# A change to a kernel

A Trainium2 kernel in Tile. Each change is traced through the code before it is run; then its result is given, and at the end why.

## The inputs

From the reference program:

~~~python
D_MODEL = 1024
BATCH = 1
SEQ = 256
DEPTH = 1
N_HEADS_A = 8
HEAD_DIM = 64
N_KV_GROUPS = 2
Q_PER_GROUP = N_HEADS_A // N_KV_GROUPS
D_ATTN = N_HEADS_A * HEAD_DIM
D_KV = N_KV_GROUPS * HEAD_DIM
CMP_BLOCK = 32
CMP_STRIDE = 16
CMP_HIDDEN = 256
SLC_BLOCK = 64
N_SELECT = 16
N_LOCAL = 2
WINDOW = 512
Q_CHUNK = 128
ATTN_SCALE = HEAD_DIM ** -0.5
NEG = -1e30
FORCE_SCORE = 1e4
D_RNN = D_MODEL
N_RNN_BLOCKS = 16
RNN_BLOCK = D_RNN // N_RNN_BLOCKS
CONV_WIDTH = 4
LRU_C = 8.0
D_FF = 4 * D_MODEL
EPS = 1e-6
IN_SIZES = (D_ATTN, D_KV, D_KV, D_KV, D_KV, D_KV, D_KV, N_HEADS_A * 3, D_RNN, D_RNN, D_MODEL, D_MODEL)
IN_SPLITS = tuple(int(v) for v in np.cumsum(IN_SIZES)[:-1])
D_IN = int(sum(IN_SIZES))
NA_HEADS = 8
NB_HEADS = 8
NB_KV_HEADS = 2
GRID_W = 64
NA_KH_MAX = 8
NA_KW = 16
WIN = 128
BLOCK = 128
ROPE_THETA = 10000.0
D_FF_2 = 2816
WIDTH_A = NA_HEADS * HEAD_DIM
WIDTH_BQ = NB_HEADS * HEAD_DIM
WIDTH_BKV = NB_KV_HEADS * HEAD_DIM
_drawn_inputs = setup_inputs
def setup_inputs(seed=0):
    out = dict(first_inputs(seed))
    for name, value in second_inputs(seed + 1).items():
        if name != "x":
            out[name + "_2"] = value
    return out
def setup_inputs(seed=0):
    import zlib
    import numpy as np
    out = dict(_drawn_inputs(seed))
    spreads = {}
    factors = {'norm1_w': 6.506,
     'cmp_pos_k': 8.0,
     'cmp_pos_v': 3.28,
     'conv_b': 3.733,
     'lru_b_a': 8.0,
     'lru_b_i': 8.0,
     'norm2_w': 2.992,
     'ffn1_norm_2': 6.591,
     'mix_norm_2': 8.0,
     'na_rpb_2': 6.469,
     'sink_logit_2': 8.0,
     'ffn2_norm_2': 7.382,
     'final_norm_2': 2.737}
    for name, (base, spread) in spreads.items():
        noise = np.random.default_rng([zlib.crc32(name.encode()), seed]).standard_normal(out[name].shape)
        drawn = base * np.exp(spread * noise) if base else spread * noise
        out[name] = __import__('jax').numpy.asarray(drawn.astype(out[name].dtype))
    for name, factor in factors.items():
        out[name] = (out[name] * factor).astype(out[name].dtype)
    return out
~~~

## The kernel

This version passes the check below. Parts that the changes do not touch are left out, as marked.

~~~python
import numpy as np
import concourse.bacc as bacc
import concourse.bass as bass
import concourse.tile as tile
from concourse import mybir
from concourse.bass_utils import run_bass_kernel_spmd
F32 = mybir.dt.float32
F32R = mybir.dt.float32r
AF = mybir.ActivationFunctionType
ALU = mybir.AluOpType
AX = mybir.AxisListType
P = 128
T = 256
# ... lines 14 to 21 left out
class Plan:
# ... lines 23 to 26 left out
    def add(self, key, name, rows, cols):
# ... lines 28 to 56 left out
def _constants():
# ... lines 58 to 60 left out
    causal = np.zeros((P, 384))
# ... lines 62 to 71 left out
    band = np.abs(q[:, :, None] - np.arange(T)[None, None, :]) <= 128
# ... lines 73 to 100 left out
def _vectors(a):
    parts = [_cols(a["norm1_w"][0])]
# ... lines 103 to 106 left out
    first = np.ascontiguousarray(np.concatenate(parts, 1))
    parts = []
# ... lines 109 to 129 left out
class Prog:
    def __init__(self, nc, tc, ctx_pools, d, dbg=None):
        self.nc, self.tc, self.d, self.dbg = nc, tc, d, dbg
        self.pools = ctx_pools
# ... lines 134 to 137 left out
        for key, name, rows, cols in blocks:
            self.plan.add(key, name, rows, cols)
        self.steps.append((fn, [b[0] for b in blocks]))
# ... lines 141 to 194 left out
    def table(self, group, **kw):
        ins = self.nc.scalar.activation(**kw)
        if not self.groups or self.groups[-1][0] != group:
            self.groups.append((group, []))
        if len(self.groups) > 1:
            for before in self.groups[-2][1]:
                self.behind(ins, before)
        self.groups[-1][1].append(ins)
        return ins
    def ps(self, tag, name):
        return self.pools[tag].tile([P, 512], F32, tag=tag, name=name)
    def big(self, name, dt=F32, shape=(P, 8, T)):
        return self.pools["big"].tile(list(shape), dt, tag="big", name=name)
    def tmp(self, name, dt=F32, n=512, tag="tmp"):
        return self.pools["tmp"].tile([P, n], dt, tag=tag, name=name)
    def small(self, shape, name, dt=F32):
        return self.pools["sm"].tile(list(shape), dt, tag="sm" + str(int(np.prod(shape[1:]))), name=name)
    def mm3(self, out, wh, wl, xh, xl, start, stop, wside=True):
# ... lines 213 to 217 left out
        for r, (a, b) in enumerate(seq):
            mm(out, a, b, start=start and r == 0, stop=stop and r == 2, skip_group_check=True)
    def split2(self, hi, lo, src, scale=1.0):
        nc = self.nc
        if isinstance(scale, float) and scale == 1.0:
            nc.scalar.activation(out=hi, in_=src, func=AF.Copy)
            nc.vector.tensor_tensor(out=lo, in0=src, in1=hi.bitcast(F32), op=ALU.subtract)
        else:
            nc.scalar.activation(out=hi, in_=src, func=AF.Copy, scale=scale)
            nc.vector.scalar_tensor_tensor(out=lo, in0=src, scalar=scale, in1=hi.bitcast(F32), op0=ALU.mult, op1=ALU.subtract)
    def fm(self, tag, name, nk, npair, x, evac, rows=None, cols=None, lead=2, hold=2, after=None, pool="g"):
# ... lines 229 to 231 left out
        def part(p, k0, k1):
            blocks = [((tag, k, n), name, rows(k), cols(n)) for k in range(k0, k1) for n in (2 * p, 2 * p + 1)]
            def fn():
                if k0 == 0:
                    st[p] = self.ps(pool, f"{tag}_{p}")
                b = st[p]
                for k in range(k0, k1):
# ... lines 239 to 242 left out
                if k1 == nk:
# ... lines 244 to 262 left out
def build(nc, tc, d, out, es, dbg=None):
    pools = {}
    def pool(name, bufs, space=None):
        kw = {"space": space} if space is not None else {}
        pools[name] = es.enter_context(tc.tile_pool(name=name, bufs=bufs, **kw))
    pool("raw", 3)
    pool("whi", 5)
    pool("wlo", 5)
# ... lines 271 to 276 stand in the diff
    PS = bass.MemoryType.PSUM
    pool("g", 3, PS)
    pool("s", 2, PS)
    pool("t", 2, PS)
    pool("o", 1, PS)
    G = Prog(nc, tc, pools, d, dbg)
    one = pools["one"]
    V = {}
    S = {}
    def keep(name, shape, dt=F32):
        t = one.tile(list(shape), dt, tag=name, name=name)
        S[name] = t
        return t
# ... lines 290 to 292 left out
    def constants(key, names):
        n = sum(CONST[k].shape[1] for k in names)
        t = one.tile([P, n], F32, tag="cst", name=key)
        o = 0
        for k in names:
            w = CONST[k].shape[1]
            S[k] = t[:, o:o + w]
            o += w
        return nc.sync.dma_start(out=t, in_=d[key])
    def both(name, shape, n=None):
# ... lines 303 to 309 stand in the diff
            nc.tensor.matmul(hb, hot[:, :P], hot, start=True, stop=True)
        warm = G.small((P, 1), "warm")
        nc.vector.memset(warm, 1.0)
        nc.scalar.activation(out=warm, in_=warm, func=AF.Sigmoid)
        ones = keep("ones", (P, 2))
        nc.vector.memset(ones, 1.0)
        nc.vector.memset(keep("mhalf", (P, 2)), -0.5)
        res = G.big("res")
        S["res"] = res
        vec = keep("vec", (P, NVEC))
# ... lines 320 to 326 left out
        vec2 = keep("vec2", (P, NVEC2))
# ... lines 328 to 334 left out
        S["u0h"], S["u0l"] = G.big("u0h", F32R), G.big("u0l", F32R)
        for k in range(8):
            G.split2(S["u0h"][:, k, :], S["u0l"][:, k, :], res[:, k, :], V["norm1"][:, k:k + 1])
    def rstd_of(ss, name, n=2, add=EPS):
        v = G.small((P, n), "v_" + name)
        nc.vector.tensor_scalar(out=v, in0=ss, scalar1=1.0 / D, scalar2=add, op0=ALU.mult, op1=ALU.add)
        r = G.small((P, n), "rs_" + name)
        nc.gpsimd.tensor_tensor(out=r, in0=v, in1=S["mhalf"][:, :n], op=ALU.pow)
# ... lines 343 to 349 stand in the diff
        if scale is None:
            nc.scalar.activation(out=dst, in_=src, func=AF.Square)
        else:
            for k in range(2):
                nc.scalar.activation(out=dst[:, k * T:(k + 1) * T], in_=src[:, k * T:(k + 1) * T], func=AF.Square,
                                     scale=scale[:, k:k + 1])
        if p:
            nc.vector.tensor_tensor(out=S[key], in0=S[key], in1=dst, op=ALU.add)
    def sumsq_cols(keys):
        b = G.ps("t", "ssq_" + keys[0])
        v = b[:, :len(keys) * 4].rearrange("p (a i c) -> p a i c", a=len(keys), i=2)
        for a, key in enumerate(keys):
            nc.vector.tensor_tensor(out=S[key][:, :T], in0=S[key][:, :T], in1=S[key][:, T:], op=ALU.add)
            for i in range(2):
                nc.tensor.matmul(v[:, a, i, :], S[key][:, i * P:(i + 1) * P], S["ones"], start=True, stop=True)
        return v
    def bcast(col, name):
        b = G.ps("t", "bc_" + name)
        for i in range(2):
            nc.tensor.transpose(b[:, i * P:(i + 1) * P], col[:, i:i + 1].to_broadcast([P, P]), S["ident"])
        r = one.tile([P, T], F32, tag="rb_" + name[:1], name="rb_" + name)
        nc.scalar.activation(out=r, in_=b[:, :T], func=AF.Copy)
# ... lines 372 to 374 left out
    def pair(t, p):
        return t[:, 2 * p:2 * p + 2, :]
    def v2(b):
        return b.rearrange("p (k t) -> p k t", k=2)
    def norm_in(key, wkey, acc):
        def nxt(p):
            if p == 0:
                S[key + "h"] = G.big(key + "h", F32R)
                S[key + "l"] = G.big(key + "l", F32R)
            for k in (2 * p, 2 * p + 1):
                G.split2(S[key + "h"][:, k, :], S[key + "l"][:, k, :], S["res"][:, k, :], V[wkey][:, k:k + 1])
            sumsq_acc(acc, p, pair(S["res"], p).rearrange("p k t -> p (k t)"))
# ... lines 387 to 390 left out
    def norm_chain(v, name):
        ss = G.small((P, 2), "ssc" + name)
# ... lines 393 to 395 left out
        S["rb" + name] = bcast(r, name)
    G.step(setup)
    xu = lambda k: (S["u0h"][:, k, :], S["u0l"][:, k, :])
    def norm0():
        G.split_to(5)
        G.load_to(4)
# ... lines 402 to 408 stand in the diff
            if p:
                nc.vector.tensor_tensor(out=S["acc1"], in0=S["acc1"], in1=sq, op=ALU.add)
        norm_fin("acc1", "A")
    def ev_kcvc(p, b):
        S["kcvc"] = b
    def kcvc_fin():
        b = S["kcvc"]
        kv = G.tmp("kv_sb")
        nc.vector.tensor_tensor(out=v2(kv), in0=v2(b), in1=two(S["rbA"]), op=ALU.mult)
        S["cmpA"] = G.big("cmpA", shape=(P, 4, 512))
        src = S["cmpA"][:, 0:2, :].rearrange("p g (k t) -> p g k t", k=2)
        S["cmp_src"] = src
        kv3 = kv.rearrange("p (k t) -> p k t", k=2)
# ... lines 422 to 441 stand in the diff
        G.behind(nc.sync.dma_start(out=S["vec2"], in_=d["vec2"]), G.raw_ins[6])
# ... lines 443 to 448 stand in the diff
        gts = keep("gates", (P, 2, 24))
        hc = G.small((P, 2), "halfcol")
        nc.vector.tensor_scalar(out=hc, in0=S["colA"], scalar1=0.5, scalar2=None, op0=ALU.mult)
        banks = [G.ps("g", f"vg{i}") for i in range(2)]
        for k in range(8):
            wh, wl = G.wt(("vg", k))
            for i in range(2):
                sl = slice(i * P, (i + 1) * P)
                G.mm3(banks[i][:, :280], wh, wl, S["u0h"][:, k, sl], S["u0l"][:, k, sl], k == 0, k == 7, wside=False)
        for i in range(2):
            for br in range(2):
                h, l = (S[key][:, i, br].rearrange("p (u c) -> p u c", u=3)[:, 0:3:2, :] for key in ("vh", "vl"))
                src = banks[i][:, br * P:(br + 1) * P].rearrange("p (g c) -> p g c", g=2)
# ... lines 462 to 467 stand in the diff
        G.plan.close()
    def cmp_x():
        t = G.big("cmpB", F32R, (P, 2, 16, 64))
        S["cxs"] = t
        for kv in range(2):
            h, l = (t[:, kv, :, 32 * a:32 * a + 32].rearrange("p j (g n) -> p g j n", g=2) for a in range(2))
            src = S["cmp_src"][:, :, kv, :].rearrange("p g (n j e) -> p g j n e", n=16, j=8)[:, :, :, :, 0]
            for a in range(2):
                sl = slice(8 * a, 8 * a + 8)
                for g in range(2):
                    G.split2(h[:, g, sl, 0:15], l[:, g, sl, 0:15], src[:, g, :, a:a + 15])
            pos = V["pos"][:, kv, None, :, None].to_broadcast([P, 2, 16, 1])
            G.split2(h[:, :, :, 15:16], l[:, :, :, 15:16], pos)
    def cmp_w1(q):
        kv, j0 = q // 4, 4 * (q % 4)
        def fn():
            if q == 0:
                S["cmph"] = G.ps("t", "cmph")
            b = S["cmph"][:, kv * T:(kv + 1) * T]
            for j in range(j0, j0 + 4):
                w = G.wt(("cw1", kv, j))
                for r in range(2):
                    nc.tensor.matmul(b[:64, :], S["cxs"][:, kv, j, :], w[r], start=j == 0 and r == 0, stop=j == 15 and r == 1,
                                     skip_group_check=True)
            if q == 7:
                hs = G.tmp("cmp_hs")
# ... lines 494 to 496 left out
    def cmp_hT():
        b = G.ps("t", "cmphT")
# ... lines 499 to 503 left out
        hid = keep("cmp_hid", (P, 2, 2, 32))
        b3 = b[:, 0:128].rearrange("p (a c) -> p a c", a=4)
        nc.vector.tensor_copy(hid.rearrange("p a b c -> p (a b) c"), b3)
        pos = S["cmp_hid"].rearrange("p a b c -> p (a b) c")[:, :, 15:16]
        h3 = hid.rearrange("p a b (g n) -> p (a b) g n", g=2)
        for g in range(2):
            nc.vector.tensor_tensor(out=h3[:, :, g, 0:15], in0=h3[:, :, g, 0:15], in1=pos.to_broadcast([P, 4, 15]), op=ALU.add)
    def cmp_fin():
        hid = S["cmp_hid"]
        u = G.tmp("cmp_u")[:, 0:128].rearrange("p (a b c) -> p a b c", a=2, b=2)
        nc.vector.scalar_tensor_tensor(out=u, in0=hid, scalar=0.044715, in1=hid, op0=ALU.mult, op1=ALU.mult)
        nc.vector.scalar_tensor_tensor(out=u, in0=u, scalar=1.0, in1=hid, op0=ALU.add, op1=ALU.mult)
        nc.scalar.activation(out=u, in_=u, func=AF.Tanh, scale=float(np.sqrt(2.0 / np.pi)))
        nc.vector.scalar_tensor_tensor(out=hid, in0=u, scalar=1.0, in1=hid, op0=ALU.add, op1=ALU.mult)
    def cmp_w2():
        hid = S["cmp_hid"]
        rep = G.tmp("cmp_rep")[:, :256].rearrange("p (h r c) -> p h r c", h=2, r=4)
        nc.vector.tensor_copy(rep, hid[:, 1, :, None, :].to_broadcast([P, 2, 4, 32]))
        b = G.ps("t", "cmpo")
        for ht in range(2):
            nc.tensor.matmul(b[:, 0:32], V["w2k"][:, ht, :], hid[:, 0, ht, :], start=ht == 0, stop=ht == 1)
# ... lines 525 to 533 stand in the diff
        t = one.tile([P, 1536], F32R, tag="side", name="vc_parts")
        S["vch"], S["vcl"] = t[:, 0:512], t[:, 512:1024]
        G.split2(S["vch"], S["vcl"], vc, 0.5)
    def gate_cols(j=None):
        g5 = S["gates"].rearrange("p i (s j b) -> p i s j b", s=2, j=4)
        return g5
    def cmp_attn():
# ... lines 541 to 552 stand in the diff
        nc.vector.tensor_tensor(out=t3, in0=t3, in1=mx[:, :, None].to_broadcast([P, 16, 16]), op=ALU.subtract)
        G.table("exp", out=t, in_=t, func=AF.Exp)
        nc.vector.tensor_tensor(out=t, in0=t, in1=S["cmp_ok"], op=ALU.mult)
        sm = G.small((P, 16), "cmpsum")
        nc.vector.tensor_reduce(out=sm, in_=t3, axis=AX.X, op=ALU.add)
        nc.vector.tensor_scalar(out=sm, in0=sm, scalar1=1e-20, scalar2=None, op0=ALU.max)
        rc = G.small((P, 16), "cmprc")
        nc.vector.reciprocal(rc, sm)
        f = G.small((P, 16), "cmpf")
        for i in range(2):
            nc.vector.tensor_tensor(out=f[:, 8 * i:8 * i + 8].rearrange("p (j s) -> p j s", j=4),
                                    in0=rc[:, 8 * i:8 * i + 8].rearrange("p (j s) -> p j s", j=4),
                                    in1=S["gates"][:, i, :].rearrange("p (s j b) -> p j s b", s=2, j=4)[:, :, :, 0], op=ALU.mult)
        nc.vector.tensor_tensor(out=t3, in0=t3, in1=f[:, :, None].to_broadcast([P, 16, 16]), op=ALU.mult)
        pt = G.ps("t", "cmppt")
# ... lines 568 to 585 stand in the diff
            o = slice(i * T, i * T + T)
            for s in range(2):
                nc.tensor.matmul(bs[s][:, o], q(s, i), kh(s), start=True, stop=False, skip_group_check=True)
# ... lines 589 to 637 stand in the diff
            res.append((h, l))
        return res
    def pv(o, pts, v, causal, start, stop):
        for kb in range(2):
            c0, c1 = (0, T) if kb == 0 else (T, 384 if causal else 512)
            q0 = P if (causal and kb) else 0
            for s in range(2):
# ... lines 645 to 674 stand in the diff
            nc.tensor.matmul(o, a[:, j * P:(j + 1) * P], x, start=False, stop=False, skip_group_check=True)
    def nsa_pv(br, j):
        vs = (S["vh"], S["vl"])
        if br == 0 and j % 2 == 0:
            S["o1"] = G.ps("o", f"o1_{j}")
# ... lines 680 to 686 stand in the diff
        pr = keep("rp", (P, 4, 8))
        cc, ta, tb, tc_ = (pr[:, i, :] for i in range(4))
        nc.gpsimd.tensor_scalar(out=ta, in0=V["lam"], scalar1=-1.0, scalar2=None, op0=ALU.mult)
        nc.vector.tensor_tensor(out=tb, in0=ta, in1=V["lam"], op=ALU.min)
        G.table("sigmoid", out=tc_, in_=tb, func=AF.Sigmoid, scale=-1.0)
        G.table("sigmoid", out=tb, in_=tb, func=AF.Sigmoid)
        nc.vector.reciprocal(tc_, tc_)
        nc.gpsimd.tensor_tensor(out=tb, in0=tb, in1=tc_, op=ALU.mult)
        w = G.small((P, 8), "sp_w")
        z = G.small((P, 8), "sp_z")
        z2 = G.small((P, 8), "sp_z2")
        nc.gpsimd.tensor_scalar(out=w, in0=tb, scalar1=2.0, scalar2=None, op0=ALU.add)
# ... lines 699 to 702 left out
        for k in (17, 15, 13, 11, 9, 7, 5, 3, 1):
            nc.gpsimd.tensor_scalar(out=w, in0=w, scalar1=1.0 / k, scalar2=None, op0=ALU.add)
# ... lines 705 to 707 left out
        nc.gpsimd.tensor_tensor(out=cc, in0=w, in1=ta, op=ALU.add)
        S["cc"] = cc
    def ev_xr(p, b):
        if p == 0:
            S["xc"] = G.big("xc")
        xc = S["xc"]
        t2 = G.tmp(f"xr{p}")
        nc.vector.tensor_tensor(out=v2(t2), in0=v2(b), in1=two(S["rbA"]), op=ALU.mult)
        x2 = v2(t2)
        for tt in range(2):
            t = 2 * p + tt
            nc.scalar.activation(out=xc[:, t, :], in_=x2[:, tt, :], func=AF.Identity, scale=V["conv3"][:, t:t + 1],
                                 bias=V["conv_b"][:, t:t + 1])
            for s in range(1, 4):
                nc.vector.scalar_tensor_tensor(out=xc[:, t, s:], in0=x2[:, tt, :T - s], scalar=V[f"conv{3 - s}"][:, t:t + 1],
                                               in1=xc[:, t, s:], op0=ALU.mult, op1=ALU.add)
        if p == 0:
            S["xch"], S["xcl"] = G.big("xc_hi", F32R), G.big("xc_lo", F32R)
        G.split2(pair(S["xch"], p), pair(S["xcl"], p), pair(xc, p))
    def lru(p):
        def fn():
            if p == 0:
                S["ra"], S["rt"] = G.big("ra"), G.big("rt")
            for t in (2 * p, 2 * p + 1):
                b = G.ps("s", f"lru{t}")
# ... lines 733 to 735 left out
                G.table("sigmoid", out=S["ra"][:, t, :], in_=b[:, :T], func=AF.Sigmoid, bias=V["b_a"][:, t:t + 1])
                ig = G.tmp(f"ig{t}")
                G.table("sigmoid", out=ig[:, :T], in_=b[:, T:], func=AF.Sigmoid, bias=V["b_i"][:, t:t + 1])
                nc.scalar.activation(out=S["rt"][:, t, :], in_=S["ra"][:, t, :], func=AF.Tanh, scale=S["cc"][:, t:t + 1])
# ... lines 740 to 742 left out
    def ev_gr(p, b):
        if p == 0:
            S["rg"] = G.big("rg")
        nc.vector.tensor_tensor(out=pair(S["rg"], p), in0=v2(b), in1=two(S["rbA"]), op=ALU.mult)
    def rnn_exp():
        for p in range(4):
            for t in (2 * p, 2 * p + 1):
                G.table("exp", out=S["ra"][:, t, :], in_=S["ra"][:, t, :], func=AF.Exp, scale=S["cc"][:, t:t + 1])
            sq = G.tmp(f"asq{p}")
            nc.scalar.activation(out=v2(sq), in_=pair(S["ra"], p), func=AF.Square)
            nc.vector.scalar_tensor_tensor(out=pair(S["rt"], p), in0=v2(sq), scalar=1.0, in1=pair(S["rt"], p), op0=ALU.add,
                                           op1=ALU.mult)
    def rnn_sqrt():
        for h in range(2):
            sl = slice(4 * h, 4 * h + 4)
            G.table("sqrt", out=S["rt"][:, sl, :], in_=S["rt"][:, sl, :], func=AF.Sqrt, scale=-1.0)
    def rnn_bt():
        for p in range(4):
            nc.vector.tensor_tensor(out=pair(S["xc"], p), in0=pair(S["xc"], p), in1=pair(S["rt"], p), op=ALU.mult)
    def rnn_gelu():
        for h in range(2):
            sl = slice(4 * h, 4 * h + 4)
            G.table("gelu", out=S["rg"][:, sl, :], in_=S["rg"][:, sl, :], func=AF.Gelu_apprx_tanh)
    def rnn_scan(p):
        sl = slice(2 * p, 2 * p + 2)
        if p == 0:
            S["rnh"] = G.big("rnn_hi", F32R)
            S["rnl"] = G.big("rnn_lo", F32R)
        for t in (2 * p, 2 * p + 1):
            nc.vector.tensor_tensor_scan(S["xc"][:, t, :], S["ra"][:, t, :], S["xc"][:, t, :], 0.0, ALU.mult, ALU.add)
        nc.vector.tensor_tensor(out=S["rg"][:, sl, :], in0=S["xc"][:, sl, :], in1=S["rg"][:, sl, :], op=ALU.mult)
        G.split2(S["rnh"][:, sl, :], S["rnl"][:, sl, :], S["rg"][:, sl, :])
    def ev_tanh(key):
        def ev(p, b):
            if p == 0:
                S[key] = G.big(key)
            t = pair(S[key], p)
# ... lines 780 to 794 stand in the diff
        G.step(lambda: nsa_T(br, j))
        if br:
            G.step(lambda: nsa_cmp_pv(j))
        G.step(lambda: nsa_pv(br, j))
        if br:
            G.step(lambda: nsa_out(j))
    def fm1(tag, cols, p, ev, pool="g"):
# ... lines 802 to 804 left out
        def fn():
            b = G.ps(pool, f"{tag}{p}")
# ... lines 807 to 813 left out
    ga, gb = ev_tanh("tga"), ev_tanh("tgb")
# ... lines 815 to 818 left out
    def merge(tag, wa, wb, ka, kb, xa, xb, rows_a, rows_b):
        done = []
        def mm(p, sfx, nk, x, key):
            b = G.ps("g", f"{tag}{sfx}{p}")
# ... lines 823 to 827 left out
            t = pair(S[key], p)
            nc.vector.scalar_tensor_tensor(out=t, in0=t, scalar=1.0, in1=v2(b), op0=ALU.add, op1=ALU.mult)
        def fin(p):
            if tag + "h" not in S:
                S[tag + "h"] = G.big(tag + "h", F32R)
                S[tag + "l"] = G.big(tag + "l", F32R)
            t = pair(S["tga"], p)
            nc.vector.tensor_tensor(out=t, in0=t, in1=pair(S["tgb"], p), op=ALU.add)
            G.split2(pair(S[tag + "h"], p), pair(S[tag + "l"], p), t)
        def branch(p, sfx):
            w, nk, x, rows = ((wa, ka, xa, rows_a), (wb, kb, xb, rows_b))[sfx == "b"]
# ... lines 839 to 842 left out
            done.append(p)
        return branch
    m1 = merge("m1", "w_up_attn", "w_up_rnn", 4, 8, lambda k: (S["aoh"][:, k, :], S["aol"][:, k, :]),
               lambda k: (S["rnh"][:, k, :], S["rnl"][:, k, :]), paired, plain)
    PARTS_1 = {
# ... lines 848 to 850 left out
        "xr": lambda p: fm1("xr", 1304, p, ev_xr), "ga": lambda p: fm1("ga", 3352, p, ga), "gr": lambda p: fm1("gr", 2328, p, ev_gr),
        "gb": lambda p: fm1("gb", 4376, p, gb), "cw": cmp_w1, "lru": lru, "scan": lambda p: G.step(lambda: rnn_scan(p)),
        "ma": lambda p: m1(p, "a"), "mb": lambda p: m1(p, "b"), "at": lambda n: [take() for _ in range(n)]}
    STEPS_1 = {"norm": norm0, "kv_fin": kcvc_fin, "cst": set_consts, "prep": rnn_prep, "cmp_x": cmp_x, "cmp_hT": cmp_hT, "cmp_fin": cmp_fin, "cmp_w2": cmp_w2, "cmp_attn": cmp_attn,
               "exp": rnn_exp, "sqrt": rnn_sqrt, "bt": rnn_bt, "gelu": rnn_gelu}
# ... lines 856 to 884 left out
        def part(p, k0, k1, post=None):
# ... lines 886 to 938 left out
        def part(p, k0, k1, side, post=None):
# ... lines 940 to 1018 left out
    def ev_ka(p, b):
# ... lines 1020 to 1026 left out
        put_k(lambda s: S["kah"][:, s, 2 * p:2 * p + 2, :], S["kal"][p], v2(t))
    def rope_tile(name, b, scale):
        t = G.tmp("rt" + name)[:, :T]
        nc.scalar.activation(out=t, in_=b, func=AF.Copy, scale=scale)
        rb = G.ps("t", "rot" + name)
        nc.tensor.matmul(rb[:, :T], S["rot"], t, start=True, stop=True)
        u = G.tmp("ru" + name)[:, :T]
        nc.vector.tensor_tensor(out=u, in0=rb[:, :T], in1=S["cossin"][:, 1, :], op=ALU.mult)
        nc.vector.tensor_tensor(out=t, in0=t, in1=S["cossin"][:, 0, :], op=ALU.mult)
        nc.vector.tensor_tensor(out=t, in0=t, in1=u, op=ALU.add)
        return t
    def ev_qb(p, b):
        if p == 0:
            S["qb"] = G.big("qb", F32R, (P, 2, 4, T))
        for k in range(2):
            j = 2 * p + k
            put_q(lambda s: S["qb"][:, s, j, :], rope_tile(f"q{j}", b[:, k * T:(k + 1) * T], 0.125))
    def z2(tag, c, p, ev, cols=None, ks=(0, 8), post=None):
        cols = cols or (lambda n: [(c + n * P, P)])
        k0, k1 = ks
        def fn():
            if k0 == 0:
                S[tag, p] = G.ps("g", f"{tag}{p}")
            b = S[tag, p]
            for k in range(k0, k1):
# ... lines 1052 to 1055 left out
            if k1 == 8:
                if post:
                    post()
                ev(p, b)
        G.step(fn, [((tag, k, n), W2, [(k * P, P)], cols(n)) for k in range(k0, k1) for n in (2 * p, 2 * p + 1)])
    def va():
# ... lines 1062 to 1068 left out
        banks = [[G.ps(("g", "s")[c], f"va{i}{c}") for c in range(2)] for i in range(2)]
        for k in range(8):
            xh, xl = x3(k)
            for c in range(2):
                wh, wl = G.wt(("va", k, c))
                for i in range(2):
                    sl = slice(i * P, (i + 1) * P)
                    G.mm3(banks[i][c][:, :320], wh, wl, xh[:, sl], xl[:, sl], k == 0, k == 7, wside=False)
        for i in range(2):
            col = S["colA"][:, i:i + 1]
            b0, b1 = (banks[i][c][:, :320].rearrange("p (h c) -> p h c", c=64) for c in range(2))
            for u, j0, nh, src in ((0, 0, 3, b0[:, 0:5:2]), (1, 0, 2, b0[:, 1:5:2]), (1, 2, 2, b1[:, 0:3:2]), (0, 3, 1, b1[:, 1:2])):
                h, l = (S[key][:, i, j0:j0 + nh, 128 * u:128 * u + 64] for key in ("vah", "val"))
                G.split2(h, l, src, col)
            h, l = (S[key][:, i].rearrange("p (u c) -> p u c", u=3)[:, 0:3:2, :] for key in ("vbh", "vbl"))
            G.split2(h, l, b1[:, 3:5], col)
    def kb():
        bk = G.ps("g", "kb")
        for k in range(8):
            xh, xl = x3(k)
# ... lines 1089 to 1098 stand in the diff
            nm = G.small((P, 4), "nm" + nm_)
            nc.vector.tensor_scalar(out=nm, in0=mx, scalar1=-1.0, scalar2=None, op0=ALU.mult)
            def fin(sm):
                f = G.small((P, 4), "f" + nm_)
# ... lines 1103 to 1109 stand in the diff
        sk = S["sink"].rearrange("p (s j) -> p s j", s=2)[:, :, j:j + 1].to_broadcast([P, 2, 2])
        def post(mx):
            m3 = mx.rearrange("p (s i) -> p s i", s=2)
            nc.vector.tensor_tensor(out=m3, in0=m3, in1=sk, op=ALU.max)
            nm = G.small((P, 4), "nm" + nm_)
            nc.vector.tensor_scalar(out=nm, in0=mx, scalar1=-1.0, scalar2=None, op0=ALU.mult)
            es = G.small((P, 4), "es" + nm_)
            nc.vector.tensor_tensor(out=es.rearrange("p (s i) -> p s i", s=2), in0=nm.rearrange("p (s i) -> p s i", s=2), in1=sk,
                                    op=ALU.add)
            nc.scalar.activation(out=es, in_=es, func=AF.Exp)
            def fin(sm):
                nc.vector.tensor_tensor(out=es, in0=es, in1=sm, op=ALU.add)
                f = G.small((P, 4), "f" + nm_)
# ... lines 1123 to 1132 stand in the diff
        if kind == "a":
            vs = (S["vah"], S["val"])
            pv(o, pts, lambda a, s, kb: vs[a][:, kb, j, 64 * s:64 * s + 128], False, True, True)
        else:
            vs = (S["vbh"], S["vbl"])
            pv(o, pts, lambda a, s, kb: vs[a][:, kb, 64 * s:64 * s + 128], False, True, True)
        if j == 0:
            S[f"y{kind}h"], S[f"y{kind}l"] = both("y" + kind, (4, T))
        if j % 2 == 1:
            G.split2(pair(S[f"y{kind}h"], j // 2), pair(S[f"y{kind}l"], j // 2), v2(S["o2"]))
    def ev_g2(key):
        def ev(p, b):
            if p == 0:
                S[key] = G.big(key + "2")
            t = pair(S[key], p)
            nc.vector.scalar_tensor_tensor(out=t, in0=v2(b), scalar=0.5, in1=two(S["rbA"]), op0=ALU.mult, op1=ALU.mult)
# ... lines 1149 to 1152 left out
    for n_, u_ in enumerate(attn2):
        queue2.append(("s", u_))
        if n_:
            queue2.append(("t", attn2[n_ - 1]))
    queue2.append(("t", attn2[-1]))
    def take2():
        kind, (br, j) = queue2.pop(0)
        if kind == "s":
            G.step(lambda: (na_scores if br == "a" else gq_scores)(j))
        else:
            G.step(lambda: b2_tail(br, j))
# ... lines 1164 to 1166 left out
    PARTS_2 = {
        "qs": lambda p: z2("qa", 0, p, ev_qa, ks=(0, 6)), "qe": lambda p: z2("qa", 0, p, ev_qa, ks=(6, 8), post=None if p else mix_fin),
        "ka": lambda p: z2("ka", 512, p, ev_ka),
        "qb": lambda p: z2("qb", 1536, p, ev_qb, lambda n: [(1536 + n * 64, 64), (1792 + n * 64, 64)]),
        "ga": lambda p: z2("ga2", 2304, p, g2a), "gb": lambda p: z2("gb2", 3328, p, g2b),
        "ma": lambda p: m2(p, "a"), "mb": lambda p: m2(p, "b"), "at": lambda n: [take2() for _ in range(n)]}
    STEPS_2 = {
        "va": (va, [(("va", k, c), W2, [(k * P, P)], ([(1024, 320)], [(1344, 192), (2176, 128)])[c]) for k in range(8) for c in range(2)]),
        "kb": (kb, [(("kb", k), W2, [(k * P, P)], [(2048, 128)]) for k in range(8)])}
# ... lines 1176 to 1182 left out
    out_proj("wo2", "w_out_2", xof("m2"), 0.5, norm_in("u4", "ffn2", "acc1"))
    def to_tok():
        ht = G.big("h_tok", shape=(P, 2, D))
        S["htok"] = ht
        fw = G.big("fw", shape=(P, D))
        S["fw"] = fw
        nc.gpsimd.dma_start(out=fw, in_=d["rows"][0, 8:8 + D].partition_broadcast(P))
        for i in range(2):
            for hh in range(2):
                b = G.ps("t", f"htok{i}{hh}")
                for k in range(4):
                    nc.tensor.transpose(b[:, k * P:(k + 1) * P], S["res"][:, 4 * hh + k, i * P:(i + 1) * P], S["ident"])
# ... lines 1195 to 1199 left out
    def last(hh, k0, k1):
        c0, w = PARTS[hh]
        end = k1 == 22
        def fn():
# ... lines 1204 to 1208 left out
            for k, i in ([(k, i) for i in range(2) for k in range(k0, k1)] if end else [(k, i) for k in range(k0, k1) for i in range(2)]):
                wh, wl = ws[k] if end else G.wt(("ld", hh, k))
                sl = slice(i * P, (i + 1) * P)
# ... lines 1212 to 1240 left out
        for k0, k1 in ((0, 2), (2, 6), (6, 10), (10, 14), (14, 18), (18, 22)):
            last(hh, k0, k1)
    return G, S
def run_steps(G, dump=None):
# ... lines 1245 to 1252 left out
    def dram(name, shape, kind="ExternalInput"):
        return nc.dram_tensor(name, shape, F32, kind=kind).ap()
# ... lines 1255 to 1286 left out
~~~

## The check

Each version is built for the chip and then run in the instruction-level simulator with its race detector on. The run must end, and the outputs must be finite and agree with the reference within bounds. A version can fail by a data race, a semaphore race, a deadlock, NaN or inf, wrong values, a read of memory that it has not written, or a refusal by the build. The simulator fills memory that was never written with NaN and refuses most reads of bytes that still belong to an earlier tile. Tile gives a tile its slot at its first write; tiles of one tag take their slots in the order in which the code first writes them, while other ready work may be reordered; a deadlock over slots is found when the kernel is built.

## Change 1, to the kernel above

~~~diff
--- before.py
+++ after.py
@@ -271,6 +271,7 @@
     pool("big", 12)
     pool("tmp", 3)
     pool("att", 2)
+    pool("half", 2)
     pool("rr", 5)
     pool("one", 1)
     pool("sm", 4)
@@ -303,7 +304,7 @@
         t = G.big(name, F32R, (P, 2) + tuple(shape))
         return t[:, 0], t[:, 1]
     def setup():
-        hot = keep("hot", (P, 512))
+        hot = G.tmp("hot")
         nc.vector.memset(hot, 1.0)
         hb = G.ps("t", "hot")
         for _ in range(3):
@@ -343,7 +344,7 @@
         return r
     def sumsq_acc(key, p, src, scale=None):
         if p == 0:
-            S[key] = pools["att"].tile([P, 512], F32, tag="att", name=key)
+            S[key] = pools["half"].tile([P, 512], F32, tag="half", name=key)
             dst = S[key]
         else:
             dst = G.tmp(f"{key}_{p}")
@@ -402,7 +403,7 @@
         G.behind(nc.sync.dma_start(out=keep("ident", (P, P)), in_=d["ident"]), G.raw_ins[4])
         for p in range(4):
             if p == 0:
-                S["acc1"] = pools["att"].tile([P, 512], F32, tag="att", name="acc1")
+                S["acc1"] = pools["half"].tile([P, 512], F32, tag="half", name="acc1")
             sq = G.tmp(f"sq{p}") if p else S["acc1"]
             ins = nc.scalar.activation(out=v2(sq), in_=pair(S["res"], p), func=AF.Square)
             G.behind(ins, G.hi_ins[5])
@@ -422,20 +423,32 @@
         for g in range(2):
             nc.gpsimd.dma_start(out=src[0:64, g], in_=kv3[64 * g:64 * g + 64])
             nc.gpsimd.dma_start(out=src[64:128, g, :, 0:T - 1], in_=kv3[64 * g:64 * g + 64, :, 1:T])
+    HALF = (slice(0, 64), slice(64, 128))
+    def put_q(q, t):
+        for s in range(2):
+            own, other = HALF[s], HALF[1 - s]
+            nc.scalar.activation(out=q(s)[own], in_=t[own], func=AF.Copy)
+            nc.vector.tensor_tensor(out=q(s)[other], in0=t[own], in1=q(s)[own].bitcast(F32), op=ALU.subtract)
+    def put_k(kh, kl, t):
+        for s in range(2):
+            own, other = HALF[s], HALF[1 - s]
+            nc.scalar.activation(out=kh(s)[own], in_=t[own], func=AF.Copy)
+            nc.scalar.activation(out=kh(s)[other], in_=t[own], func=AF.Copy)
+            nc.vector.tensor_tensor(out=kl[own], in0=t[own], in1=kh(s)[own].bitcast(F32), op=ALU.subtract)
     def ev_q(p, b):
         if p == 0:
-            S["qh"], S["ql"] = both("q_1", (4, T))
+            S["q"] = G.big("q_1", F32R, (P, 2, 4, T))
         t = G.tmp(f"q{p}")
         nc.vector.scalar_tensor_tensor(out=v2(t), in0=v2(b), scalar=0.125, in1=two(S["rbA"]), op0=ALU.mult, op1=ALU.mult)
-        G.split2(pair(S["qh"], p), pair(S["ql"], p), v2(t))
+        put_q(lambda s: S["q"][:, s, 2 * p:2 * p + 2, :], v2(t))
     def ev_k(p, b):
         t = G.big("k_1", F32R, (P, 2048))
-        S["kh"], S["kl"] = (t[:, 512 * a:512 * a + 512].rearrange("p (b t) -> p b t", b=2) for a in range(2))
-        S["pch"], S["pcl"] = t[:, 1024:1280], t[:, 1280:1536]
-        S["kch"], S["kcl"] = t[:, 1536:1568], t[:, 1568:1600]
+        S["kh"] = t[:, 0:1024].rearrange("p (s b t) -> p s b t", s=2, b=2)
+        S["kl"] = t[:, 1024:1536].rearrange("p (b t) -> p b t", b=2)
+        S["pch"], S["pcl"] = t[:, 1536:1792], t[:, 1792:2048]
         t = G.tmp("k_sb")
         nc.vector.tensor_tensor(out=v2(t), in0=v2(b), in1=two(S["rbA"]), op=ALU.mult)
-        G.split2(S["kh"], S["kl"], v2(t))
+        put_k(lambda s: S["kh"][:, s], S["kl"], v2(t))
     W1 = "w_in"
     def set_consts():
         G.load_to(6)
@@ -443,6 +456,7 @@
         G.behind(constants("cst1", CONST_1), G.raw_ins[6])
     def vg():
         t = G.big("v_1", F32R, (P, 2048))
+        S["kc"] = t[:, 1536:1600].rearrange("p (s c) -> p s c", s=2)
         S["vh"], S["vl"] = (t[:, 768 * a:768 * a + 768].rearrange("p (i b c) -> p i b c", i=2, b=2) for a in range(2))
         for v in (S["vh"], S["vl"]):
             nc.gpsimd.memset(v[:, :, :, 64:128].bitcast(F32), 0.0)
@@ -462,6 +476,12 @@
                 G.split2(h, l, src, S["colA"][:, i:i + 1])
             nc.scalar.activation(out=gts[:, i, :], in_=banks[i][:, 256:280], func=AF.Tanh, scale=hc[:, i:i + 1])
         nc.vector.tensor_scalar(out=gts, in0=gts, scalar1=1.0, scalar2=0.5, op0=ALU.add, op1=ALU.mult)
+        S["gA"], S["gB"] = keep("gateA", (P, 4, 6)), keep("gateB", (P, 4, 2))
+        g = gts.rearrange("p i (s j b) -> p i j s b", s=2, j=4)
+        ga = S["gA"].rearrange("p j (s e) -> p j s e", s=2)
+        for e, i, br in ((0, 0, 1), (1, 0, 2), (2, 1, 1)):
+            nc.gpsimd.tensor_copy(ga[:, :, :, e], g[:, i, :, :, br])
+        nc.gpsimd.tensor_copy(S["gB"], g[:, 1, :, :, 2])
     def vg_step():
         G.plan.close()
         G.step(vg, [(("vg", k), W1, [(k * P, P)], [(896, P), (1152, 152)]) for k in range(8)])
@@ -525,9 +545,10 @@
         for ht in range(2):
             nc.tensor.matmul(b[:, 64:128], rep[:, ht].rearrange("p r c -> p (r c)"), V["w2v"][:, ht, :],
                              start=ht == 0, stop=ht == 1, skip_group_check=True)
-        kc = G.small((P, 32), "kc")
-        nc.vector.tensor_tensor(out=kc, in0=b[:, 0:32], in1=S["kcmask"], op=ALU.mult)
-        G.split2(S["kch"], S["kcl"], kc, 0.5)
+        kc = b[:, 0:32].rearrange("p (s n) -> p s n", s=2)
+        kl = G.small((P, 32), "kcl").rearrange("p (s n) -> p s n", s=2)
+        G.split2(S["kc"][:, :, 0:16], kl, kc, 0.5)
+        nc.vector.tensor_tensor(out=S["kc"][:, :, 16:32], in0=kl, in1=S["kcmask"].rearrange("p (s n) -> p s n", s=2), op=ALU.mult)
         vc = G.tmp("vc")
         nc.vector.tensor_tensor(out=vc.rearrange("p (s c) -> p s c", s=8), in0=b[:, None, 64:128].to_broadcast([P, 8, 64]),
                                 in1=S["vcmask"][:, :, None].to_broadcast([P, 8, 64]), op=ALU.mult)
@@ -541,12 +562,16 @@
         b = G.ps("s", "cmps")
         for i in range(2):
             for j in range(4):
-                o = i * 128 + j * 32
-                sl = slice(i * P, (i + 1) * P)
-                for r, (a, c) in enumerate(((S["qh"], S["kch"]), (S["ql"], S["kch"]), (S["qh"], S["kcl"]))):
-                    nc.tensor.matmul(b[:, o:o + 32], a[:, j, sl], c, start=r == 0, stop=r == 2, skip_group_check=True)
+                for s in range(2):
+                    o = i * 256 + j * 64 + s * 32
+                    nc.tensor.matmul(b[:, o:o + 32], S["q"][:, s, j, i * P:(i + 1) * P], S["kc"][:, s, :], start=True, stop=True,
+                                     skip_group_check=True)
         t = G.tmp("cmpt", n=256)
-        nc.vector.tensor_tensor(out=t, in0=b[:, 0:256], in1=S["cmp_add"], op=ALU.add)
+        b3 = b.rearrange("p (a u n) -> p a u n", u=2, n=16)
+        nc.vector.tensor_tensor(out=t.rearrange("p (a n) -> p a n", n=16), in0=b3[:, :, 0, :],
+                                in1=S["cmp_add"].rearrange("p (a n) -> p a n", n=16), op=ALU.add)
+        nc.vector.tensor_tensor(out=t.rearrange("p (a n) -> p a n", n=16), in0=t.rearrange("p (a n) -> p a n", n=16),
+                                in1=b3[:, :, 1, :], op=ALU.add)
         t3 = t.rearrange("p (a n) -> p a n", n=16)
         mx = G.small((P, 16), "cmpm")
         nc.vector.tensor_reduce(out=mx, in_=t3, axis=AX.X, op=ALU.max)
@@ -568,18 +593,6 @@
         for i in range(2):
             nc.tensor.transpose(pt[:, i * P:(i + 1) * P], t[:, i * P:(i + 1) * P], S["ident"])
         G.split2(S["pch"], S["pcl"], pt[:, :T])
-    HALF = (slice(0, 64), slice(64, 128))
-    def put_q(q, t):
-        for s in range(2):
-            own, other = HALF[s], HALF[1 - s]
-            nc.scalar.activation(out=q(s)[own], in_=t[own], func=AF.Copy)
-            nc.vector.tensor_tensor(out=q(s)[other], in0=t[own], in1=q(s)[own].bitcast(F32), op=ALU.subtract)
-    def put_k(kh, kl, t):
-        for s in range(2):
-            own, other = HALF[s], HALF[1 - s]
-            nc.scalar.activation(out=kh(s)[own], in_=t[own], func=AF.Copy)
-            nc.scalar.activation(out=kh(s)[other], in_=t[own], func=AF.Copy)
-            nc.vector.tensor_tensor(out=kl[own], in0=t[own], in1=kh(s)[own].bitcast(F32), op=ALU.subtract)
     def scores2(name, q, kh, kl):
         bs = [G.ps("s", f"S{name}{s}") for s in range(2)]
         for i in range(2):
@@ -589,49 +602,27 @@
             for s in range(2):
                 nc.tensor.matmul(bs[s][:, o], q(s, i)[HALF[s]], kl[HALF[s]], start=False, stop=True, skip_group_check=True)
         return bs
-    def scores(name, q, k, ncol):
-        bs = [G.ps("s", f"S{name}{s}") for s in range(2)]
-        for i, (o, k0, k1) in enumerate(ncol):
-            for r, (a, c) in enumerate(((0, 0), (1, 0), (0, 1))):
-                for s in range(2):
-                    nc.tensor.matmul(bs[s][:, o:o + k1 - k0], q(a, s, i), k(c, s, k0, k1), start=r == 0, stop=r == 2,
-                                     skip_group_check=True)
-        return bs
-    def softmax(name, bs, ncol, mask, post):
-        t = pools["att"].tile([P, 2, 512], F32, tag="att", name="att" + name)
-        mx = G.small((P, 4), "mx" + name)
-        for s in range(2):
-            for i, (o, k0, k1) in enumerate(ncol):
-                w = k1 - k0
-                nc.vector.tensor_tensor_reduce(out=t[:, s, o:o + w], in0=bs[s][:, o:o + w], in1=mask(s, i, w), scale=1.0,
-                                               scalar=-3e38, op0=ALU.add, op1=ALU.max, accum_out=mx[:, 2 * s + i:2 * s + i + 1])
+    def softmax(name, segs, post):
+        n = len(segs)
+        mx = G.small((P, n), "mx" + name)
+        for c, (t, b, mask) in enumerate(segs):
+            nc.vector.tensor_tensor_reduce(out=t, in0=b, in1=mask, scale=1.0, scalar=-3e38, op0=ALU.add, op1=ALU.max,
+                                           accum_out=mx[:, c:c + 1])
         nm, fin = post(mx)
-        sm = G.small((P, 4), "sm" + name)
-        for s in range(2):
-            for i, (o, k0, k1) in enumerate(ncol):
-                w = k1 - k0
-                c = 2 * s + i
-                G.table("exp", out=t[:, s, o:o + w], in_=t[:, s, o:o + w], func=AF.Exp, bias=nm[:, c:c + 1],
-                        accum_out=sm[:, c:c + 1])
+        sm = G.small((P, n), "sm" + name)
+        for c, (t, b, mask) in enumerate(segs):
+            G.table("exp", out=t, in_=t, func=AF.Exp, bias=nm[:, c:c + 1], accum_out=sm[:, c:c + 1])
         f = fin(sm)
-        for s in range(2):
-            for i, (o, k0, k1) in enumerate(ncol):
-                w = k1 - k0
-                c = 2 * s + i
-                nc.vector.tensor_scalar(out=t[:, s, o:o + w], in0=t[:, s, o:o + w], scalar1=f[:, c:c + 1], scalar2=None,
-                                        op0=ALU.mult)
-        return t
-    def probs_T(name, t, ncol):
+        for c, (t, b, mask) in enumerate(segs):
+            nc.vector.tensor_scalar(out=t, in0=t, scalar1=f[:, c:c + 1], scalar2=None, op0=ALU.mult)
+    def probs_T(name, tiles):
         res = []
         for s in range(2):
             pt = G.ps("t", f"pt{name}{s}")
-            n = 0
-            for kb in range(2):
-                for i, (o, k0, k1) in enumerate(ncol):
-                    if kb * P >= k1:
-                        continue
-                    nc.tensor.transpose(pt[:, n:n + P], t[:, s, o + kb * P:o + (kb + 1) * P], S["ident"])
-                    n += P
+            ts = tiles(s)
+            n = len(ts) * P
+            for e, t in enumerate(ts):
+                nc.tensor.transpose(pt[:, e * P:(e + 1) * P], t, S["ident"])
             h = pools["rr"].tile([P, 512], F32R, tag="rr", name=f"pth{name}{s}")
             l = pools["rr"].tile([P, 512], F32R, tag="rr", name=f"ptl{name}{s}")
             G.split2(h[:, :n], l[:, :n], pt[:, :n])
@@ -645,30 +636,50 @@
                 for r, (a, x) in enumerate(((0, 0), (1, 0), (0, 1))):
                     nc.tensor.matmul(o[:, q0:T], v(a, s, kb), pts[s][x][:, c0:c1], start=start and kb + s + r == 0,
                                      stop=stop and kb + s == 2 and r == 2, skip_group_check=True)
-    CAUSAL = ((0, 0, 128), (128, 0, 256))
-    FULL = ((0, 0, 256), (256, 0, 256))
-    def nsa_scores(br, j):
-        nm_ = f"n{br}{j}"
-        qs = (S["qh"], S["ql"])
-        ks = (S["kh"], S["kl"])
-        bs = scores(nm_, lambda a, s, i: qs[a][64 * s:64 * s + 64, j, i * P:(i + 1) * P],
-                    lambda a, s, k0, k1: ks[a][64 * s:64 * s + 64, br, k0:k1], CAUSAL)
+    def nsa_scores(u, j):
+        nm_ = f"n{u}{j}"
+        kh, kl, n = S["kh"], S["kl"], 3 if u == 0 else 1
+        qs = lambda s, i: S["q"][:, s, j, i * P:(i + 1) * P]
+        if u == 0:
+            bs = [G.ps("s", f"S{nm_}{s}") for s in range(2)]
+            parts = [(lambda s: bs[s][:, 0:T], 0, lambda k: k[:, :, 0:P]), (lambda s: bs[s][:, T:2 * T], 1, lambda k: k[:, 0, :])]
+        else:
+            b = G.ps("s", f"S{nm_}")
+            parts = [(lambda s: b[:, s * T:s * T + T], 1, lambda k: k[:, 1, :])]
+        for o, i, keys in parts:
+            for s in range(2):
+                nc.tensor.matmul(o(s), qs(s, i), keys(kh[:, s]), start=True, stop=False, skip_group_check=True)
+                nc.tensor.matmul(o(s), qs(s, i)[HALF[s]], keys(kl)[HALF[s]], start=False, stop=True, skip_group_check=True)
+        first, second = S["causal"][:, 0:P], S["causal"][:, P:3 * P]
+        if u == 0:
+            t = pools["att"].tile([P, 2, 512], F32, tag="att", name="att" + nm_)
+            segs = [(t[:, s, o:o + w], bs[s][:, o:o + w], m) for s in range(2)
+                    for o, w, m in ((0, P, first), (P, P, first), (T, T, second))]
+            g = S["gA"][:, j]
+        else:
+            t = pools["half"].tile([P, 2, T], F32, tag="half", name="att" + nm_)
+            segs = [(t[:, s], b[:, s * T:s * T + T], second) for s in range(2)]
+            g = S["gB"][:, j]
         def post(mx):
-            nm = G.small((P, 4), "nm" + nm_)
+            nm = G.small((P, 2 * n), "nm" + nm_)
             nc.vector.tensor_scalar(out=nm, in0=mx, scalar1=-1.0, scalar2=None, op0=ALU.mult)
             def fin(sm):
                 nc.vector.tensor_scalar(out=sm, in0=sm, scalar1=1e-20, scalar2=None, op0=ALU.max)
-                f = G.small((P, 4), "f" + nm_)
+                f = G.small((P, 2 * n), "f" + nm_)
                 nc.vector.reciprocal(f, sm)
-                g = S["gates"].rearrange("p i (s j b) -> p s i j b", s=2, j=4)[:, :, :, j, br + 1]
-                nc.vector.tensor_tensor(out=f.rearrange("p (s i) -> p s i", s=2), in0=f.rearrange("p (s i) -> p s i", s=2),
-                                        in1=g, op=ALU.mult)
+                nc.vector.tensor_tensor(out=f, in0=f, in1=g, op=ALU.mult)
                 return f
             return nm, fin
-        t = softmax(nm_, bs, CAUSAL, lambda s, i, w: S["causal"][:, 0:128] if i == 0 else S["causal"][:, 128:384], post)
-        S["at" + nm_] = t
+        softmax(nm_, segs, post)
+        S[f"at{u}{j}"] = t
     def nsa_T(br, j):
-        S[f"pt{br}{j}"] = probs_T(f"n{br}{j}", S[f"atn{br}{j}"], CAUSAL)
+        a = S[f"at0{j}"]
+        if br == 0:
+            tiles = lambda s: [a[:, s, 0:P], a[:, s, T:T + P], a[:, s, T + P:2 * T]]
+        else:
+            w = S[f"at1{j}"]
+            tiles = lambda s: [a[:, s, P:T], w[:, s, 0:P], w[:, s, P:T]]
+        S[f"pt{br}{j}"] = probs_T(f"n{br}{j}", tiles)
     def nsa_cmp_pv(j):
         o = S["o1"][:, (j % 2) * T:(j % 2) * T + T]
         for a, x in ((S["vch"], S["pch"]), (S["vcl"], S["pch"]), (S["vch"], S["pcl"])):
@@ -680,7 +691,7 @@
         o = S["o1"][:, (j % 2) * T:(j % 2) * T + T]
         pv(o, S[f"pt{br}{j}"], lambda a, s, kb: vs[a][:, kb, br, 64 * s:64 * s + 128], True, br == 0, br == 1)
     def nsa_out(j):
-        S["aoh"], S["aol"] = S["qh"], S["ql"]
+        S["aoh"], S["aol"] = S["q"][:, 0], S["q"][:, 1]
         if j % 2 == 1:
             G.split2(pair(S["aoh"], j // 2), pair(S["aol"], j // 2), v2(S["o1"]))
     def rnn_prep():
@@ -780,15 +791,15 @@
             nc.vector.tensor_tensor(out=t, in0=v2(b), in1=two(S["rbA"]), op=ALU.mult)
             nc.scalar.activation(out=t, in_=t, func=AF.Tanh, scale=0.5)
         return ev
-    attn = [(br, j) for j in range(4) for br in range(2)]
     queue = []
-    for n_, u_ in enumerate(attn):
-        queue.append(("s", u_))
-        if n_:
-            queue.append(("t", attn[n_ - 1]))
-    queue.append(("t", attn[-1]))
+    for j_ in range(4):
+        queue.append(("s", 0, j_))
+        if j_:
+            queue.append(("t", 1, j_ - 1))
+        queue += [("s", 1, j_), ("t", 0, j_)]
+    queue.append(("t", 1, 3))
     def take():
-        kind, (br, j) = queue.pop(0)
+        kind, br, j = queue.pop(0)
         if kind == "s":
             G.step(lambda: nsa_scores(br, j))
             return
@@ -1089,10 +1100,14 @@
             wh, wl = G.wt(("kb", k))
             G.mm3(bk[:, :T], wh, wl, xh, xl, k == 0, k == 7)
         put_k(lambda s: S["kbh"][:, s, :], S["kbl"], rope_tile("k", bk[:, :T], 1.0))
+    def full_softmax(name, bs, mask, post):
+        t = pools["att"].tile([P, 2, 512], F32, tag="att", name="att" + name)
+        softmax(name, [(t[:, s, i * T:i * T + T], bs[s][:, i * T:i * T + T], mask(s, i)) for s in range(2) for i in range(2)], post)
+        return t
     def na_scores(j):
         nm_ = f"a{j}"
         bs = scores2(nm_, lambda s, i: S["qa"][:, s, j, i * P:(i + 1) * P], lambda s: S["kah"][:, s, j, :], S["kal"][j // 2][:, j % 2, :])
-        def mask(s, i, w):
+        def mask(s, i):
             e = 2 if i == 0 else 0
             return S["nab"][j // 2][:, 2 * (j % 2) + s, e:e + 4, :].rearrange("p e j -> p (e j)")
         def post(mx):
@@ -1103,7 +1118,7 @@
                 nc.vector.reciprocal(f, sm)
                 return f
             return nm, fin
-        S["at" + nm_] = softmax(nm_, bs, FULL, mask, post)
+        S["at" + nm_] = full_softmax(nm_, bs, mask, post)
     def gq_scores(j):
         nm_ = f"b{j}"
         bs = scores2(nm_, lambda s, i: S["qb"][:, s, j, i * P:(i + 1) * P], lambda s: S["kbh"][:, s, :], S["kbl"])
@@ -1123,10 +1138,11 @@
                 nc.vector.reciprocal(f, es)
                 return f
             return nm, fin
-        S["at" + nm_] = softmax(nm_, bs, FULL, lambda s, i, w: S["band"][:, i * T:(i + 1) * T], post)
+        S["at" + nm_] = full_softmax(nm_, bs, lambda s, i: S["band"][:, i * T:(i + 1) * T], post)
     def b2_tail(kind, j):
         nm_ = f"{kind}{j}"
-        pts = probs_T(nm_, S["at" + nm_], FULL)
+        t = S["at" + nm_]
+        pts = probs_T(nm_, lambda s: [t[:, s, i * T + kb * P:i * T + (kb + 1) * P] for kb in range(2) for i in range(2)])
         if j % 2 == 0:
             S["o2"] = G.ps("o", f"o2_{nm_}")
         o = S["o2"][:, (j % 2) * T:(j % 2) * T + T]
~~~

### Trace

1. The hunks in order.
- New SBUF pool "half", 2 slots, 2 KiB per partition each.
- `hot` moves from `keep` to the "tmp" tag.
- `sumsq_acc` and `norm0`: accumulators move from "att" to "half".
- `put_q`, `put_k` move up; `S["q"]` is (P,2,4,T); `k_1` is re-cut into kh, kl, pch, pcl.
- `vg`: `S["kc"]` takes columns 1536:1600 of `v_1`.
- `gateA`, `gateB` are filled by GpSimd copies.
- `cmp_w2`: `kc` becomes a PSUM view, split into `S["kc"]` and a small tile `kl`.
- `cmp_attn`: 16 single matmuls fill bank `cmps`; two adds read it.
- `scores` removed; `softmax`, `probs_T` take lists.
- `nsa_scores`, `nsa_T`, `nsa_out`, the queue order; `full_softmax` and `b2_tail` in the second block.

2. Space. "half" adds 4096 bytes, `hot` frees 2048, the gate tiles add 96 + 32 bytes before padding. The total cannot be formed from the printed lines. `k_1` ends at column 2048 and `kc` starts where `vl` ends (768 + 768 = 1536), so nothing overlaps.

3. `put_q` and `put_k` on the new shapes. For s = 0, ScalarE writes `q(0)[0:64]` from `t[0:64]`; VectorE writes `q(0)[64:128]` = t − hi, both inputs starting at partition 0. For s = 1 both inputs start at 64. All 128 partitions of `S["q"][:, s, 2p:2p+2]` are written. `kh(s)` holds hi of group s in both halves, and `kl[own]` holds lo. A 128-row matmul of q(s) with kh(s) gives qh·kh + ql·kh.

4. Gate copies. `gts` is SBUF, legal for GpSimd. `ga[:, :, :, e]` is (P,4,2), as is `g[:, i, :, :, br]`. Column s*3+e meets `segs` index c = 3s + e: (i=0, gate 1), (i=0, gate 2), (i=1, gate 1). `gB` column s is (i=1, gate 2). The old index `br + 1` gave the same gates.

5. `cmp_w2`, what `b[:, 0:32]` holds. `hid[:, 0, ht, :]` has columns (g, n). The old code multiplied by `kcmask` and contracted paired q over 128 partitions, which implies `w2k` repeats its 64 columns on both halves and the mask selects partition half g for column group g. New: `S["kc"][:, s, 0:16]` is hi on all partitions, giving (qh + ql)·kh. `S["kc"][:, s, 16:32]` is lo masked to the half where q(s) holds hi, giving qh·kl. The mask's construction is left out, including whether it also zeroes n = 15; `cmp_add` and `cmp_ok` act on that column afterwards.

6. The operands of that split. With scale 0.5, `split2` runs `nc.scalar.activation(out=hi, ...)` into F32R, then `scalar_tensor_tensor(out=lo, in0=src, in1=hi.bitcast(F32))`: one PSUM input, one SBUF input. `kl` is F32 from `G.small`, is never a matmul operand, and the masked product lands in the F32R tile. ScalarE and VectorE read one bank; the VectorE read depends on `hi`, and the `vc` read follows on the VectorE queue, which the Trainium skill, page "PSUM — Partial Sum Buffer", calls strict FIFO.

7. `cmp_attn` offsets. o = 256i + 64j + 32s runs 0, 32, 64, …, 480, filling 512 columns. Each matmul is `start=True, stop=True`, so clearing the bits harms no open group. In `b3`, a = o/32 = 8i + 2j + s, and u picks the hi or lo sixteen. In `t`, column 16a + n = 128i + 32j + 16s + n, the old layout. Each add has one PSUM input. `t3` is formed after the adds.

8. `nsa_scores`, values and bits. u = 0, part one: `keys(kh[:, s])` is (P, 2, 128), written to `bs[s][:, 0:256]` as branch 0 then branch 1 for query tile 0. Part two writes `bs[s][:, 256:512]`, branch 0, tile 1. Each start matmul is directly followed by its accumulating partner, so the later `start=True` in the same bank comes after the group is closed. For u = 1, columns 0:256 (s=0) close before 256:512 (s=1) open. Masks: `first` is 128 wide, `second` is 128:384, as before.

9. Do two row tiles write one bank at once? For u = 1 the order into bank `b` is: M1 128 rows (s=0), M2 rows 0:64, M3 128 rows (s=1), M4 rows 64:128. The Trainium skill, page "PSUM — Partial Sum Buffer", says two TensorE writes from different row tiles of one tiling mode into one bank × quadrant collide. M2 and M4 are such a pair: rows 0:64 and 64:128, all 128 output partitions, same bank. The old code gave each s its own bank, `bs[s]`; the new `b = G.ps("s", f"S{nm_}")` drops that.

10. What separates M2 from M4? Only M3, with no semaphore. M3 occupies all 128 rows. The Trainium skill, page "TensorE: Matmul & The Clock Gate", states that matmuls start and end in program order and that weight loads overlap running matmuls when the row group differs. Order of start and end does not exclude overlap: the page shows different row tiles running together. That a full-array matmul fences the two half tiles is likely physically, since M3 needs rows M2 uses and M4 needs rows M3 uses. So M4 streams after M3, which streams after M2; the pair is never adjacent. For u = 0, `bs[0]` sees only rows 0:64 halves and `bs[1]` only 64:128.

11. `nsa_T`. br = 0: `a[:, s, 0:128]` (tile 0, keys 0), `256:384` (tile 1, keys 0), `384:512` (tile 1, keys 1), matching `pv`'s columns 0:256 and 256:384. br = 1: `a[:, s, 128:256]`, then `w` 0:128 and 128:256. All 512 columns of `a` are written by the three segments. `b2_tail` keeps the order kb outer, i inner.

12. Slots. Queue: s00, s10, t00, s01, t10, s11, t01, s02, t11, …, t13. `at00` is last read in t10, while `at01` is written in s01: two "att" slots. `at02` follows t10. `at10` is freed in t10, before s11; at most one is live beside an accumulator in "half". `acc1` from `norm0` is consumed by `norm_fin`. Bank "o": t02 opens a new tile after t11 and `nsa_out(1)`. The "s" tag: s10 takes the slot freed by the mask-add of s00. "sm2" tiles per u = 1: mx, nm, sm, f, four slots; `hc`, `v`, `ss` are short-lived, but `S["colA"]` is read in `vg`, and whether it holds an "sm2" slot or `vg` precedes attention is decided in left-out lines. `mx` dies at `nm`, so three slots suffice for `f`.

13. `nsa_out(1)` overwrites `S["q"][:, 0:2, 0:2]` after s00, s10, s01 and s11 have read j = 0, 1; s02 reads j = 2 only. `cmp_attn` feeds `nsa_cmp_pv(0)`, which comes earlier.

14. Weighing. Values, shapes, slots and written-bits close. The riskiest new access is the shared bank `b` for u = 1, with half-row matmuls from rows 0:64 and 64:128; the 128-row `nc.tensor.matmul(o(s), qs(s, i), keys(kh[:, s]), start=True, ...)` between them closes it. A bank conflict report is the next most likely result, then lack of space. The forecast is a pass.

Verdict before the run: it passes the check (chance of passing: 62 in 100).

### Result

The version failed with a data race.

~~~text
PsumBankConflict: PSUM bank conflict (core 0): PE WRITE(Sn10_1169) and the earlier PE WRITE(Sn10_1169) both use PSUM bank 4, partitions 0-31, and nothing orders them: the earlier instruction is PE instruction #623 and engine PE is only synchronized with PE instructions through #585. PSUM collision: two Tensor Engine matmuls from different row tiles (stationary operands at SBUF partitions 0 and 64, tiling mode 64x128) write the same PSUM bank quadrant (partitions 0-127 and 0-127) without ordering. The PE array runs different row tiles of one tiling mode concurrently; on trn2 this is NRT error 1004 (PSUM_COLLISION) at 4 or more fp32 columns per matmul and silently wrong sums at 1-2 columns.
Prior Instruction I-1171 :  PE Matmult out=[dt.float32@Sn10_1169_set:[[512, 128], [1, 256]]] in=[dt.float32r@k_1_452_set+1280:[[2048, 64], [1, 256]], dt.float32r@q_1_311_set+128:[[2048, 64], [1, 128]]] start_tensor_calc=False stop_tensor_calc=True tile_size=(64, 128) tile_position=(0, 0) 
Current Instruction I-1173 :  PE Matmult out=[dt.float32@Sn10_1169_set+256:[[512, 128], [1, 256]]] in=[dt.float32r@k_1_452_set+132352:[[2048, 64], [1, 256]], dt.float32r@q_1_311_set+132224:[[2048, 64], [1, 128]]] start_tensor_calc=False stop_tensor_calc=True tile_size=(64, 128) tile_position=(64, 0)  update:S[PE_49]+=4
~~~

## Trying a fix

Step 9 found this. In the message, I-1171 is its M2 (tile position (0, 0), columns from 0) and I-1173 its M4 (position (64, 0), output at +256), both in bank 4, tile Sn10; the checker gives the full-array matmul between no credit as ordering. Each s needs its own bank.

~~~diff
--- before.py
+++ after.py
@@ -641,10 +641,9 @@
         kh, kl, n = S["kh"], S["kl"], 3 if u == 0 else 1
         qs = lambda s, i: S["q"][:, s, j, i * P:(i + 1) * P]
+        bs = [G.ps("s", f"S{nm_}{s}") for s in range(2)]
         if u == 0:
-            bs = [G.ps("s", f"S{nm_}{s}") for s in range(2)]
             parts = [(lambda s: bs[s][:, 0:T], 0, lambda k: k[:, :, 0:P]), (lambda s: bs[s][:, T:2 * T], 1, lambda k: k[:, 0, :])]
         else:
-            b = G.ps("s", f"S{nm_}")
-            parts = [(lambda s: b[:, s * T:s * T + T], 1, lambda k: k[:, 1, :])]
+            parts = [(lambda s: bs[s][:, 0:T], 1, lambda k: k[:, 1, :])]
         for o, i, keys in parts:
             for s in range(2):
@@ -659,5 +658,5 @@
         else:
             t = pools["half"].tile([P, 2, T], F32, tag="half", name="att" + nm_)
-            segs = [(t[:, s], b[:, s * T:s * T + T], second) for s in range(2)]
+            segs = [(t[:, s], bs[s][:, 0:T], second) for s in range(2)]
             g = S["gB"][:, j]
         def post(mx):
~~~

For u = 1, rows 0:64 now write only `bs[0]` and rows 64:128 only `bs[1]`, as for u = 0. Pool "s" has two slots; both tiles of a unit are live together, and the next unit waits for the VectorE mask-adds that read them. No PSUM space is added. The masks, gates and column order of `t` are unchanged. What remains is a second fault hidden behind the first, such as a wrong value in the compressed branch, so a pass is likely. Chance of passing: 87 in 100.

The patched version passed the check.

The run confirms that a bank per s for u = 1 closes the race and that no second fault lay behind it in this check; the patched version was not run on a chip. The patch cures the fault: it separates the two half-row tiles and adds no wait between them. It gives up the shared bank `b`, so a u = 1 unit now takes both slots of pool "s". `scores2` and u = 0 already used `bs[s]` and need no mending.

## Why change 1 failed

The deciding rule is in the message and in the Trainium skill, page "PSUM — Partial Sum Buffer": different row tiles cannot use one bank at the same time, and software must synchronize them. The checker gave no credit to the full-array matmul in between. Before the change, the 64-row matmuls of each s wrote their own `bs[s]`. The skill page measures error 1004 for such colliding writes on a chip; whether a 128-row matmul between them prevents the overlap was not run.

The trace in hindsight. Step 9 named the exact pair and the rule. Step 10 dismissed it: "That a full-array matmul fences the two half tiles is likely physically", then "the pair is never adjacent". A guess was turned into an ordering. The same step had already set down "with no semaphore" and "Order of start and end does not exclude overlap". The printed code showed the one protection dropped for u = 1, with no wait in its place. Step 14 repeated the error in "between them closes it".

Step 12's "s10 takes the slot freed by the mask-add of s00" is right for the failing version's single tile `b`; in the patched version s10 needs both slots of the "s" tag. The offsets in steps 2, 7 and 11 recount correctly.

To carry over. When a change puts two PSUM outputs into one bank, list the stationary operand's start partition for every matmul of fewer than 128 rows that writes it; two different row tiles of one tiling mode need separate banks, different output quadrants of the bank, or a semaphore wait or an explicit drain between them, and this check does not count a full-array matmul issued between them as ordering.
